# Retiming of the mixing of the three dilated-attention patterns within the dilated stage's software schedule

A Trainium2 kernel in raw Bass, reviewed for correctness before it was run.

## The reference

~~~python
import math
import jax, jax.numpy as jnp
from jax import lax
import numpy as np
D_MODEL = 1024
BATCH = 1
SEQ = 2048
DEPTH = 1
D_MIX = D_MODEL
HEAD_DIM = 64
W_A = D_MIX // 4
W_B = D_MIX // 4
W_C = D_MIX - W_A - W_B
N_HEADS_A = W_A // HEAD_DIM
N_Q_HEADS = W_C // HEAD_DIM
GQA_GROUP = 4
N_KV_HEADS = N_Q_HEADS // GQA_GROUP
KV_W = N_KV_HEADS * HEAD_DIM
CHUNK = 128
CONV_WIDTH = 31
CONV_PAD = CONV_WIDTH // 2
WINDOW = 128
BLOCK = 128
N_BUCKETS = 32
MAX_DISTANCE = 128
LN_EPS = 1e-5
NEG_INF = -1e30
DEEPNORM_ALPHA = (2 * DEPTH) ** 0.25
DEEPNORM_BETA = (8 * DEPTH) ** -0.25
SPLITS = (W_A, W_A, W_A,
          W_B, W_B, W_B,
          W_C, KV_W, KV_W, W_C)
D_IN = 3 * W_A + 3 * W_B + 2 * W_C + 2 * KV_W
def layer_norm(x, g, b):
    xf = x.astype(jnp.float32)
    mu = jnp.mean(xf, axis=-1, keepdims=True)
    var = jnp.mean(jnp.square(xf - mu), axis=-1, keepdims=True)
    y = (xf - mu) * lax.rsqrt(var + LN_EPS)
    return (y * g.astype(jnp.float32) + b.astype(jnp.float32)).astype(x.dtype)
def t5_bucket(rel):
    nb = N_BUCKETS // 2
    max_exact = nb // 2
    ret = jnp.where(rel > 0, nb, 0)
    n = jnp.abs(rel)
    nf = jnp.maximum(n, 1).astype(jnp.float32)
    large = max_exact + (jnp.log(nf / max_exact) / math.log(MAX_DISTANCE / max_exact)
                         * (nb - max_exact)).astype(jnp.int32)
    large = jnp.minimum(large, nb - 1)
    return ret + jnp.where(n < max_exact, n, large)
def band_geometry(seq):
    nblk = seq // BLOCK
    qq = jnp.arange(BLOCK)[:, None]
    kk = jnp.arange(3 * BLOCK)[None, :]
    rel = kk - BLOCK - qq
    in_window = jnp.abs(rel) <= WINDOW
    key_pos = jnp.arange(nblk)[:, None] * BLOCK - BLOCK + jnp.arange(3 * BLOCK)[None, :]
    valid = (key_pos >= 0) & (key_pos < seq)
    mask = in_window[None] & valid[:, None, :]
    return rel, mask
def mixer_spatial_gating(u, v, gate, ln_g, ln_b, w_s, b_s):
    bsz, seq, _ = u.shape
    u = jax.nn.gelu(u)
    v = layer_norm(jax.nn.gelu(v), ln_g, ln_b)
    v = v.reshape(bsz, seq // CHUNK, CHUNK, N_HEADS_A, HEAD_DIM)
    v = jnp.einsum('hij,bcjhd->bcihd', w_s, v) + b_s.T[None, None, :, :, None]
    return u * v.reshape(bsz, seq, W_A) * jax.nn.silu(gate)
def mixer_conformer_conv(a, b, gate, conv_w, conv_b, ln_g, ln_b):
    y = a * jax.nn.sigmoid(b)
    y = lax.conv_general_dilated(
        y, conv_w[:, None, :], window_strides=(1,), padding=[(CONV_PAD, CONV_PAD)],
        dimension_numbers=('NWC', 'WIO', 'NWC'), feature_group_count=W_B) + conv_b
    y = layer_norm(y, ln_g, ln_b)
    return jax.nn.silu(y) * jax.nn.silu(gate)
def mixer_window_attention(q, k, v, gate, sink, bias, mask):
    bsz, seq, _ = q.shape
    nblk = seq // BLOCK
    q = q.reshape(bsz, nblk, BLOCK, N_KV_HEADS, GQA_GROUP, HEAD_DIM)
    def band(t):
        t = t.reshape(bsz, seq, N_KV_HEADS, HEAD_DIM)
        t = jnp.pad(t, ((0, 0), (BLOCK, BLOCK), (0, 0), (0, 0)))
        t = t.reshape(bsz, nblk + 2, BLOCK, N_KV_HEADS, HEAD_DIM)
        return jnp.concatenate([t[:, :nblk], t[:, 1:nblk + 1], t[:, 2:]], axis=2)
    kb, vb = band(k), band(v)
    s = jnp.einsum('bnqkgd,bnskd->bnkgqs', q, kb).astype(jnp.float32) * (HEAD_DIM ** -0.5)
    s = jnp.where(mask[None, :, None, None], s + bias, NEG_INF)
    sk = sink.astype(jnp.float32).reshape(1, 1, N_KV_HEADS, GQA_GROUP, 1, 1)
    m = jnp.maximum(jnp.max(s, axis=-1, keepdims=True), sk)
    p = jnp.exp(s - m)
    p = p / (jnp.sum(p, axis=-1, keepdims=True) + jnp.exp(sk - m))
    o = jnp.einsum('bnkgqs,bnskd->bnqkgd', p.astype(vb.dtype), vb)
    return o.reshape(bsz, seq, W_C) * jax.nn.silu(gate)
def first_inputs(seed: int = 0) -> dict:
    key = jax.random.key(seed)
    ks = jax.random.split(key, 20)
    f32 = jnp.float32
    nrm = lambda k, shape: jax.random.normal(k, shape, f32)
    return {
        'x': nrm(ks[0], (BATCH, SEQ, D_MODEL)),
        'ln_in_g': 1.0 + 0.05 * nrm(ks[1], (D_MODEL,)),
        'ln_in_b': 0.02 * nrm(ks[2], (D_MODEL,)),
        'w_in': nrm(ks[3], (DEPTH, D_MODEL, D_IN)) * D_MODEL ** -0.5,
        'gmlp_ln_g': 1.0 + 0.05 * nrm(ks[4], (DEPTH, W_A)),
        'gmlp_ln_b': 0.02 * nrm(ks[5], (DEPTH, W_A)),
        'w_spatial': nrm(ks[6], (DEPTH, N_HEADS_A, CHUNK, CHUNK)) * CHUNK ** -0.5,
        'b_spatial': 1.0 + 0.1 * nrm(ks[7], (DEPTH, N_HEADS_A, CHUNK)),
        'conv_w': nrm(ks[8], (DEPTH, CONV_WIDTH, W_B)) * CONV_WIDTH ** -0.5,
        'conv_b': 0.02 * nrm(ks[9], (DEPTH, W_B)),
        'conv_ln_g': 1.0 + 0.05 * nrm(ks[10], (DEPTH, W_B)),
        'conv_ln_b': 0.02 * nrm(ks[11], (DEPTH, W_B)),
        'attn_sink': 0.5 * nrm(ks[12], (DEPTH, N_Q_HEADS)),
        'rel_bias': 0.5 * nrm(ks[13], (N_BUCKETS, N_Q_HEADS)),
        'w_out': nrm(ks[14], (DEPTH, D_MIX, D_MODEL)) * (D_MIX ** -0.5) * DEEPNORM_BETA,
        'post_ln_g': 1.0 + 0.05 * nrm(ks[15], (DEPTH, D_MODEL)),
        'post_ln_b': 0.02 * nrm(ks[16], (DEPTH, D_MODEL)),
    }
def first_block(x, ln_in_g, ln_in_b, w_in, gmlp_ln_g, gmlp_ln_b, w_spatial, b_spatial,
              conv_w, conv_b, conv_ln_g, conv_ln_b, attn_sink, rel_bias, w_out,
              post_ln_g, post_ln_b):
    seq = x.shape[1]
    split_points = np.cumsum(SPLITS)[:-1].tolist()
    rel, mask = band_geometry(seq)
    bias = rel_bias.astype(jnp.float32)[t5_bucket(rel)]
    bias = jnp.transpose(bias, (2, 0, 1)).reshape(N_KV_HEADS, GQA_GROUP, BLOCK, 3 * BLOCK)
    x = layer_norm(x, ln_in_g, ln_in_b)
    for l in range(DEPTH):
        h = jnp.einsum('bsd,de->bse', x, w_in[l])
        au, av, ag, ba, bb, bg, cq, ck, cv, cg = jnp.split(h, split_points, axis=-1)
        ya = mixer_spatial_gating(au, av, ag, gmlp_ln_g[l], gmlp_ln_b[l],
                                  w_spatial[l], b_spatial[l])
        yb = mixer_conformer_conv(ba, bb, bg, conv_w[l], conv_b[l],
                                  conv_ln_g[l], conv_ln_b[l])
        yc = mixer_window_attention(cq, ck, cv, cg, attn_sink[l], bias, mask)
        y = jnp.einsum('bse,ed->bsd', jnp.concatenate([ya, yb, yc], axis=-1), w_out[l])
        x = layer_norm(DEEPNORM_ALPHA * x + y, post_ln_g[l], post_ln_b[l])
    return x
ATTN_WIDTH = 3 * D_MODEL // 4
N_ATTN_HEADS = ATTN_WIDTH // HEAD_DIM
CONV_WIDTH_2 = D_MODEL - ATTN_WIDTH
MIX_WIDTH = ATTN_WIDTH + CONV_WIDTH_2
IN_WIDTH = 4 * ATTN_WIDTH + 4 * CONV_WIDTH_2
CONV_K = 3
DILATED_PATTERNS = ((128, 1), (512, 4), (2048, 16))
ROPE_THETA = 10000.0
NORM_EPS = 1e-6
def rmsnorm(x, g):
    xf = x.astype(jnp.float32)
    y = xf * lax.rsqrt(jnp.mean(xf * xf, axis=-1, keepdims=True) + NORM_EPS)
    return (y * g.astype(jnp.float32)).astype(x.dtype)
def rope(t, pos):
    half = t.shape[-1] // 2
    inv_freq = ROPE_THETA ** (-jnp.arange(half, dtype=jnp.float32) * 2.0 / t.shape[-1])
    ang = pos.astype(jnp.float32)[:, None] * inv_freq[None, :]
    cos = jnp.cos(ang)[None, :, None, :]
    sin = jnp.sin(ang)[None, :, None, :]
    tf = t.astype(jnp.float32)
    t1, t2 = tf[..., :half], tf[..., half:]
    out = jnp.concatenate([t1 * cos - t2 * sin, t2 * cos + t1 * sin], axis=-1)
    return out.astype(t.dtype)
def banded_window_attn(q, k, v, window_keys):
    N, L, H, hd = q.shape
    Lp = -(-L // BLOCK) * BLOCK
    padw = ((0, 0), (0, Lp - L), (0, 0), (0, 0))
    q, k, v = jnp.pad(q, padw), jnp.pad(k, padw), jnp.pad(v, padw)
    nb = Lp // BLOCK
    qb = q.reshape(N, nb, BLOCK, H, hd)
    kb = k.reshape(N, nb, BLOCK, H, hd)
    vb = v.reshape(N, nb, BLOCK, H, hd)
    shift = ((0, 0), (1, 0), (0, 0), (0, 0), (0, 0))
    kk = jnp.concatenate([jnp.pad(kb, shift)[:, :-1], kb], axis=2)
    vv = jnp.concatenate([jnp.pad(vb, shift)[:, :-1], vb], axis=2)
    s = jnp.einsum('nbqhd,nbkhd->nbhqk', qb, kk).astype(jnp.float32) * (hd ** -0.5)
    qi = jnp.arange(BLOCK)[:, None]
    kj = jnp.arange(2 * BLOCK)[None, :]
    dist = qi + BLOCK - kj
    key_abs = jnp.arange(nb)[:, None, None] * BLOCK + kj[None] - BLOCK
    valid = (dist >= 0)[None] & (dist <= window_keys)[None] & (key_abs >= 0)
    s = jnp.where(valid[None, :, None], s, -jnp.inf)
    m = jnp.max(s, axis=-1, keepdims=True)
    p = jnp.exp(s - m)
    den = jnp.sum(p, axis=-1, keepdims=True)
    lse = (m + jnp.log(den))[..., 0]
    o = jnp.einsum('nbhqk,nbkhd->nbqhd', (p / den).astype(v.dtype), vv)
    o = o.reshape(N, Lp, H, hd)[:, :L]
    lse = lse.transpose(0, 1, 3, 2).reshape(N, Lp, H)[:, :L]
    return o, lse
def dilated_window_attn(q, k, v, window, dilation):
    B, S, H, hd = q.shape
    L = S // dilation
    def to_res(t):
        return t.reshape(B, L, dilation, H, hd).transpose(0, 2, 1, 3, 4).reshape(B * dilation, L, H, hd)
    o, lse = banded_window_attn(to_res(q), to_res(k), to_res(v), window // dilation)
    o = o.reshape(B, dilation, L, H, hd).transpose(0, 2, 1, 3, 4).reshape(B, S, H, hd)
    lse = lse.reshape(B, dilation, L, H).transpose(0, 2, 1, 3).reshape(B, S, H)
    return o, lse
def causal_depthwise_conv(u, w):
    S = u.shape[1]
    up = jnp.pad(u, ((0, 0), (CONV_K - 1, 0), (0, 0)))
    y = up[:, 0:S] * w[0]
    for j in range(1, CONV_K):
        y = y + up[:, j:j + S] * w[j]
    return y
def second_inputs(seed: int = 0) -> dict:
    key = jax.random.key(seed)
    ks = jax.random.split(key, 6)
    x = jax.random.normal(ks[0], (BATCH, SEQ, D_MODEL), jnp.float32)
    norm_pre_g = 1.0 + 0.01 * jax.random.normal(ks[1], (D_MODEL,), jnp.float32)
    w_in = jax.random.normal(ks[2], (D_MODEL, IN_WIDTH), jnp.float32) * D_MODEL ** -0.5
    conv_w = jax.random.normal(ks[3], (CONV_K, CONV_WIDTH_2), jnp.float32) * CONV_K ** -0.5
    w_out = jax.random.normal(ks[4], (MIX_WIDTH, D_MODEL), jnp.float32) * MIX_WIDTH ** -0.5
    norm_post_g = 1.0 + 0.01 * jax.random.normal(ks[5], (D_MODEL,), jnp.float32)
    return {"x": x, "norm_pre_g": norm_pre_g, "w_in": w_in, "conv_w": conv_w,
            "w_out": w_out, "norm_post_g": norm_post_g}
def second_block(x, norm_pre_g, w_in, conv_w, w_out, norm_post_g):
    B, S, _ = x.shape
    pos = jnp.arange(S)
    for _layer in range(DEPTH):
        h = rmsnorm(x, norm_pre_g)
        z = jnp.einsum('bsd,de->bse', h, w_in)
        A, C = ATTN_WIDTH, CONV_WIDTH_2
        cuts = np.cumsum([A, A, A, A, C, C, C])
        q, k, v, g_attn, c_h, c_b, c_c, g_conv = jnp.split(z, cuts, axis=-1)
        q = rope(q.reshape(B, S, N_ATTN_HEADS, HEAD_DIM), pos)
        k = rope(k.reshape(B, S, N_ATTN_HEADS, HEAD_DIM), pos)
        v = v.reshape(B, S, N_ATTN_HEADS, HEAD_DIM)
        outs, lses = [], []
        for window, dilation in DILATED_PATTERNS:
            o_i, lse_i = dilated_window_attn(q, k, v, window, dilation)
            outs.append(o_i)
            lses.append(lse_i)
        mix_w = jax.nn.softmax(jnp.stack(lses, axis=0), axis=0)
        o = jnp.sum(mix_w[..., None] * jnp.stack(outs, axis=0).astype(jnp.float32), axis=0)
        attn_out = o.astype(x.dtype).reshape(B, S, ATTN_WIDTH) * jax.nn.silu(g_attn)
        conv_out = c_b * causal_depthwise_conv(c_c * c_h, conv_w.astype(x.dtype))
        conv_out = conv_out * jax.nn.silu(g_conv)
        mixed = jnp.concatenate([attn_out, conv_out], axis=-1)
        y = jnp.einsum('bse,ed->bsd', mixed, w_out)
        x = x + rmsnorm(y, norm_post_g)
    return x
def setup_inputs(seed=0):
    out = dict(first_inputs(seed))
    for name, value in second_inputs(seed + 1).items():
        if name != "x":
            out[name + "_2"] = value
    return out
def reference(
    x, ln_in_g, ln_in_b, w_in, gmlp_ln_g, gmlp_ln_b, w_spatial, b_spatial, conv_w, conv_b,
    conv_ln_g, conv_ln_b, attn_sink, rel_bias, w_out, post_ln_g, post_ln_b, norm_pre_g_2,
    w_in_2, conv_w_2, w_out_2, norm_post_g_2,
):
    x = first_block(
        x, ln_in_g, ln_in_b, w_in, gmlp_ln_g, gmlp_ln_b, w_spatial, b_spatial, conv_w, conv_b,
        conv_ln_g, conv_ln_b, attn_sink, rel_bias, w_out, post_ln_g, post_ln_b,
    )
    return second_block(
        x, norm_pre_g_2, w_in_2, conv_w_2, w_out_2, norm_post_g_2,
    )
_drawn_inputs = setup_inputs
def setup_inputs(seed=0):
    import zlib
    import numpy as np
    out = dict(_drawn_inputs(seed))
    spreads = {}
    factors = {'gmlp_ln_g': 7.308,
     'gmlp_ln_b': 8.0,
     'b_spatial': 3.601,
     'conv_b': 8.0,
     'conv_ln_g': 6.17,
     'conv_ln_b': 8.0,
     'attn_sink': 64.0,
     'rel_bias': 3.238,
     'norm_pre_g_2': 3.735,
     'norm_post_g_2': 46.444}
    for name, (base, spread) in spreads.items():
        noise = np.random.default_rng([zlib.crc32(name.encode()), seed]).standard_normal(out[name].shape)
        drawn = base * np.exp(spread * noise) if base else spread * noise
        out[name] = __import__('jax').numpy.asarray(drawn.astype(out[name].dtype))
    for name, factor in factors.items():
        out[name] = (out[name] * factor).astype(out[name].dtype)
    return out
~~~

## The kernel before

This version passed the check below.

Parts that the change does not touch are left out, as marked.

~~~python
import itertools
import concourse.bass as bass
from concourse import mybir
F32 = mybir.dt.float32
FR = mybir.dt.float32r
FH = mybir.dt.float16
BF = mybir.dt.bfloat16
ALU = mybir.AluOpType
ACT = mybir.ActivationFunctionType
S, D = 2048, 1024
NT = S // 128
NEG = -1e30
LN_EPS = 1e-5
RMS_EPS = 1e-6
DEEPNORM = 2 ** 0.25
PATTERNS = (1, 4, 16)
STRIPES = {1: 16, 4: 4, 16: 1}
PSCALE = 1024.0
VW = 194
PW = 132
class Sem:
    def __init__(self, h):
# ... lines 23 to 37 left out
def two_block_program(nc, A, out, ctx, stack):
    pe, act, dve, pool, sp = (Engine(e) for e in (nc.tensor, nc.scalar, nc.vector, nc.gpsimd, nc.sync))
    named, spare, handed, serial = {}, {}, {}, itertools.count()
    KEPT = ("c_first", "c_rest", "g_set", "w_in", "a_w", "d_w", "g_w", "ow0", "ow1")
    def kind_of(name):
        return name[:2] if name[:2] in ("p_", "a_", "d_", "g_", "yp") else "dma"
    def sem(name):
        if name not in named:
            kind = kind_of(name)
            old = spare.get(kind)
            named[name] = old.pop() if old else Sem(ctx.enter_context(nc.semaphore(f"{name}_{next(serial)}")))
# ... lines 49 to 52 left out
    def begin():
        for name, s in list(named.items()):
            s.base = s.n
            kind = kind_of(name)
# ... lines 57 to 67 left out
    def scratch(name, shape, dt=F32):
        return nc.dram_tensor("scr_" + name, shape, dt, kind="Internal").ap()
    def f(ap):
        return ap.bitcast(F32)
    def sb(name, shape, dt=F32, scope=ctx):
        return scope.enter_context(nc.sbuf_tensor(name, shape, dt))
    def sbs(name, n, shape, dt=F32, scope=ctx):
        return [sb(f"{name}{i}", shape, dt, scope) for i in range(n)]
    banks = [ctx.enter_context(nc.psum_tensor(f"bank{i}", [128, 512], F32)) for i in range(8)]
# ... lines 77 to 98 left out
    FIRST, REST = (c_first, 48), (c_rest, 128)
    POWER = (g_set, 1)
# ... lines 101 to 115 left out
    def products(dst, a, b, n):
        ins = None
        for k in range(n):
            (ah, al), (bh, bl) = a(k), b(k)
# ... lines 120 to 182 left out
    STEPS = {"f": (("f", 0), ("f", 1)), "n": (("n", 0), ("n", 1)), "fv": (("f", 0), ("v", 0))}
# ... lines 184 to 187 left out
    def norm_stage(tag, scope, src, gain, shift, gain_ready, x_ready, late, xh, xl, keep, wts, outs, heads, ones):
# ... lines 189 to 245 left out
        def dve_scale(g):
# ... lines 247 to 256 left out
            if keep:
                m_out, r_out = mu_in[:, 4 * g:4 * g + 4], rs_in[:, 4 * g:4 * g + 4]
                nc.vector.tensor_copy(m_out, mean).then_inc(*d_st.up())
                nc.vector.tensor_scalar(r_out, var, LN_EPS, None, ALU.add).then_inc(*d_st.up())
            else:
                r_out = rs[:]
# ... lines 263 to 265 left out
                dve.wait_ge(*d_st.now())
                nc.vector.tensor_scalar(r_out, r_out, RMS_EPS, None, ALU.add).then_inc(*d_st.up())
            dve.wait_ge(*d_st.now())
            dve.wait_ge(*g_pw.at(g + 1))
            for t in range(4):
                if keep:
                    nc.vector.tensor_scalar(xs[t][:], xs[t][:], m_out[:, t:t + 1], r_out[:, t:t + 1], ALU.subtract, ALU.mult).then_inc(*d_sc.up())
                else:
                    nc.vector.tensor_scalar(xs[t][:], xs[t][:], r_out[:, t:t + 1], None, ALU.mult).then_inc(*d_sc.up())
        def pool_power(g):
            r_out = rs_in[:, 4 * g:4 * g + 4] if keep else rs[:]
# ... lines 277 to 298 left out
        def act_program():
            take_over(act)
            for item in work:
                if item[0] == "load" and wts.chunks[item[1]]["fast"]:
                    wts.act_hi(item[1])
                elif item[0] == "turn":
                    g = item[1]
                    for k in range(8):
# ... lines 307 to 309 left out
                        act.wait_ge(*gain_ready)
                        bias = {} if shift is None else {"bias": shift[:, k:k + 1]}
                        nc.scalar.activation(xf[m % 2][:], bank[:], ACT.Identity, scale=gain[:, k:k + 1], **bias).then_inc(*a_turn.up())
                        act.wait_ge(*a_turn.now())
# ... lines 314 to 612 left out
    def spatial_stage(scope, wts, first, xh, xl):
# ... lines 614 to 628 left out
        LAST = {"ws": 1, "sp": 3, "cb": 2}
        def advance():
            for piece in list(open_):
                work.append(tuple(piece))
                piece[2] += 1
# ... lines 634 to 730 left out
        def dve_moments(src, m):
# ... lines 732 to 739 left out
            dve.wait_ge(*d_st.now())
            nc.vector.tensor_scalar(rs[k][:, :, 0], mv[k][:, :, 1], LN_EPS, None, ALU.add).then_inc(*d_st.up())
        def dve_normalise(dst, src, m):
            k = m % 4
# ... lines 744 to 846 left out
    class OutWeights:
        def __init__(self, tag, scope, w, width, bufs, hi, lo):
# ... lines 849 to 851 left out
            self.dma = sems("ow", bufs)
            self.dma0, self.lo_sem, self.lo0, self.per = [s.n for s in self.dma], None, 0, 0
        def cols(self, c):
            return slice(self.width * c, self.width * c + self.width)
# ... lines 856 to 866 left out
    def window_stage(scope, Y, wo_hi, wo_lo):
# ... lines 868 to 884 left out
        N = 8 * NT
# ... lines 886 to 965 left out
        def dve_program():
            dve.wait_ge(*REST)
            nc.vector.tensor_scalar(nsink[:], sink[:], -1.0, None, ALU.mult).then_inc(*d_ns.up())
            for s in range(N + 6):
                u = s
# ... lines 971 to 992 left out
                if 0 <= u < N and units[u]["h"] == 7:
# ... lines 994 to 1000 left out
                    dve.wait_ge(*d_nm.now())
                    nc.vector.tensor_scalar(m[:, 3, :], m[:, 3, :], 0.5 / PSCALE, None, ALU.mult).then_inc(*d_nm.up())
                    dve.wait_ge(*d_nm.now())
                    dve.wait_ge(*p_o.at(u + 1))
# ... lines 1005 to 1054 left out
    def project_stage(scope, Y, wo):
# ... lines 1056 to 1121 left out
        def dve_program():
# ... lines 1123 to 1125 left out
            for n in range(NT):
# ... lines 1127 to 1142 left out
                dve.wait_ge(*d_st.now())
                nc.vector.tensor_scalar(rs[:, k:k + 1], mv[:, k, 1:2], LN_EPS, None, ALU.add).then_inc(*d_st.up())
            dve_finish(NT - 1)
        def pool_residual(n):
# ... lines 1147 to 1151 left out
        def pool_program():
            pool.wait_ge(*c_in.at(64))
            for n in ("g", "b"):
                nc.gpsimd.tensor_scalar(bc[n][:], bc[n][:], DEEPNORM, None, ALU.mult).then_inc(*g_bc.up())
            pool_residual(0)
            pool_residual(1)
# ... lines 1158 to 1192 left out
    def rope_stage(scope, wts, first, xh, xl):
# ... lines 1194 to 1207 left out
        N = len(tiles)
# ... lines 1209 to 1258 left out
                if m % 8 == 0:
                    wts.sp_load(first + m // 8 + 1)
                if m >= 2:
                    sp_store(m - 2)
                sp.wait_ge(*a_q.at(m + 1))
                sp.wait_ge(*d_rp.at(3 * (m - 1)))
                for p in range(0, 128, 32):
                    nc.sync.dma_start(qr[m % 2][p:p + 32, :], qf[m % 3][p ^ 32:(p ^ 32) + 32, :]).then_inc(*r_in[m % 2].up(16))
            sp_store(N - 2)
            sp_store(N - 1)
        sp_program()
        pool_program()
        dve_program()
        act_program()
        pe_program()
    def gate_stage(scope, wts, first, xh, xl):
        begin()
        s_out, h_out, l_out = sems("sf", 3), sems("sh", 2), sems("sl", 2)
        p_mm = sem("p_mm")
        a_hc, a_t, a_bh = sem("a_hc"), sem("a_t"), sem("a_bh")
        d_z, d_hc, d_cv, d_bg, d_bs, d_bl, d_si = (sem("d_" + n) for n in ("z", "hc", "cv", "bg", "bs", "bl", "si"))
        fbuf, tbuf = sbs("s3s", 3, [128, 512], F32, scope), sbs("s3st", 2, [128, 512], F32, scope)
        hbuf, lbuf = sbs("s3sh", 2, [128, 512], FR, scope), sbs("s3sl", 2, [128, 512], FR, scope)
        uin, acc = sb("uin", [128, 18, 128], scope=scope), sb("acc2", [128, S], scope=scope)
        taps = uin[:].rearrange("p r l -> p (r l)")
        kinds = (("hc", 0), ("bg", 0), ("gate", 0), ("hc", 1), ("bg", 1), ("gate", 1), ("gate", 2))
        bk, tiles, t_n, t_free = Banks(range(8)), [], 0, [(p_mm, 0)] * 2
        count = dict.fromkeys(("ha", "hd", "ba", "bt", "gate"), 0)
        for n, (what, c) in enumerate(kinds):
            for g in range(4):
                for kind, step in STEPS[wts.chunks[first + n]["kind"]]:
                    i = index_of(kind, step, g)
                    key = {"hc": "ha" if i < 4 else "hd", "bg": "ba" if i < 4 else "bt", "gate": "gate"}[what]
                    count[key] += 1
                    k = count[key]
                    freed = {"ha": a_hc.at(k), "hd": d_hc.at(k), "ba": d_bg.at(k), "bt": d_bs.at(2 * k - 1), "gate": d_si.at(k)}[key]
                    x = dict(n=n, what=key, c=c, g=g, kind=kind, step=step, i=i, k=k, mm=len(tiles) + 1, bank=bk.take(freed))
                    if key in ("bt", "gate"):
                        x["t"], x["t_before"], x["tk"] = t_n % 2, t_free[t_n % 2], t_n + 1
                        t_free[t_n % 2] = d_bl.at(k) if key == "bt" else d_si.at(k)
                        t_n += 1
                    tiles.append(x)
            wts.spent[first + n] = p_mm.at(len(tiles))
        def pe_program():
            for x in tiles:
                bank, before = x["bank"]
                pe.wait_ge(*wts.ready[first + x["n"]])
                pe.wait_ge(*before)
                pe_dense(x["kind"], x["step"], x["g"], first + x["n"], wts, xh, xl, bank).then_inc(*p_mm.up())
        def act_program():
            for x in tiles:
                bank, what, k = x["bank"][0], x["what"], x["k"]
                if what == "ha":
                    i4 = 4 * (x["i"] % 4)
                    act.wait_ge(*p_mm.at(x["mm"]))
                    act.wait_ge(*d_cv.at(3 * x["c"]))
                    nc.scalar.activation(uin[:, 2 + i4:6 + i4, :], bank[:].rearrange("p (r l) -> p r l", r=4), ACT.Copy).then_inc(*a_hc.up())
                elif what in ("bt", "gate"):
                    act.wait_ge(*p_mm.at(x["mm"]))
                    act.wait_ge(*x["t_before"])
                    nc.scalar.activation(tbuf[x["t"]][:], bank[:], ACT.Tanh, scale=0.5).then_inc(*a_t.up())
                    if what == "bt":
                        act.wait_ge(*d_bs.at(2 * k))
                        act.wait_ge(*h_out[(k - 1) % 2].at(16 * ((k - 1) // 2)))
                        act.wait_ge(*d_bl.at(k - 2))
                        nc.scalar.activation(hbuf[(k - 1) % 2][:], tbuf[x["t"]][:], ACT.Copy).then_inc(*a_bh.up())
        def dve_program():
            for x in tiles:
                bank, what, k, c = x["bank"][0], x["what"], x["k"], x["c"]
                s = 512 * (x["i"] % 4)
                if what == "ha" and x["i"] == 0:
                    dve.wait_ge(*d_cv.at(3 * c))
                    nc.vector.memset(uin[:, 0:2, 0:1], 0.0).then_inc(*d_z.up())
                elif what == "hd":
                    dve.wait_ge(*p_mm.at(x["mm"]))
                    dve.wait_ge(*a_hc.at(k))
                    i4 = 4 * (x["i"] % 4)
                    own = uin[:, 2 + i4:6 + i4, :]
                    nc.vector.tensor_tensor(own, bank[:].rearrange("p (r l) -> p r l", r=4), own, ALU.mult).then_inc(*d_hc.up())
                    if x["i"] == 7:
                        dve.wait_ge(*d_hc.now())
                        dve.wait_ge(*d_z.now())
                        nc.vector.tensor_copy(uin[:, 0:2, 1:128], uin[:, 16:18, 0:127]).then_inc(*d_z.up())
                        dve.wait_ge(*d_z.now())
                        dve.wait_ge(*REST)
                        dve.wait_ge(*d_bl.at(4 * c))
                        nc.vector.tensor_scalar(acc[:], taps[:, 0:S], cw2[:, c, 0:1], None, ALU.mult).then_inc(*d_cv.up())
                        for m in range(1, 3):
                            dve.wait_ge(*d_cv.now())
                            nc.vector.scalar_tensor_tensor(acc[:], taps[:, 128 * m:128 * m + S], cw2[:, c, m:m + 1], acc[:], ALU.mult, ALU.add).then_inc(*d_cv.up())
                elif what == "ba":
                    dve.wait_ge(*p_mm.at(x["mm"]))
                    dve.wait_ge(*d_cv.at(3 * c + 3))
                    nc.vector.tensor_tensor(acc[:, s:s + 512], bank[:], acc[:, s:s + 512], ALU.mult).then_inc(*d_bg.up())
                elif what == "bt":
                    tb, hb, lb = tbuf[x["t"]], hbuf[(k - 1) % 2], lbuf[(k - 1) % 2]
                    dve.wait_ge(*a_t.at(x["tk"]))
                    nc.vector.scalar_tensor_tensor(tb[:], tb[:], 1.0, bank[:], ALU.add, ALU.mult).then_inc(*d_bs.up())
                    dve.wait_ge(*d_bs.now())
                    dve.wait_ge(*d_bg.at(k))
                    nc.vector.scalar_tensor_tensor(tb[:], tb[:], 0.5, acc[:, s:s + 512], ALU.mult, ALU.mult).then_inc(*d_bs.up())
                    dve.wait_ge(*a_bh.at(k))
                    dve.wait_ge(*l_out[(k - 1) % 2].at(16 * ((k - 1) // 2)))
                    nc.vector.scalar_tensor_tensor(lb[:], tb[:], 1.0, f(hb[:]), ALU.mult, ALU.subtract).then_inc(*d_bl.up())
                elif what == "gate":
                    dve.wait_ge(*a_t.at(x["tk"]))
                    dve.wait_ge(*s_out[(k - 1) % 3].at(16 * ((k - 1) // 3)))
                    nc.vector.scalar_tensor_tensor(fbuf[(k - 1) % 3][:], tbuf[x["t"]][:], 1.0, bank[:], ALU.add, ALU.mult).then_inc(*d_si.up())
        def pool_program():
            for n in range(len(kinds) - 1):
                wts.pool_split(first + n + 1)
        def sp_program():
            for m, x in enumerate(tiles):
                if m % 8 == 0 and first + m // 8 + 1 < len(wts.chunks):
                    wts.sp_load(first + m // 8 + 1)
                k, c = x["k"], x["c"]
                if x["what"] == "bt":
                    s, b = slice(512 * (x["i"] % 4), 512 * (x["i"] % 4) + 512), (k - 1) % 2
                    sp.wait_ge(*a_bh.at(k))
                    nc.sync.dma_start(c2h[128 * c:128 * c + 128, s], f(hbuf[b][:])).then_inc(*h_out[b].up(16))
                    sp.wait_ge(*d_bl.at(k))
                    nc.sync.dma_start(c2l[128 * c:128 * c + 128, s], f(lbuf[b][:])).then_inc(*l_out[b].up(16))
                elif x["what"] == "gate":
                    b = (k - 1) % 3
                    sp.wait_ge(*d_si.at(k))
                    nc.sync.dma_start(natural(sg2, 256 * c, x["i"]), fbuf[b][:].rearrange("p (u c) -> p u c", u=2)).then_inc(*s_out[b].up(16))
        sp_program()
        pool_program()
        dve_program()
        act_program()
        pe_program()
    def dilated_stage(late_scope, out_dst):
        begin()
        kept = sbs("kept", 2, [128, NT, PW], F32, late_scope)
        part_rows = sbs("prow", 2, [128, NT, PW], F32, late_scope)
        cm, gt = sbs("cm", 2, [128, 4, 2, PW], F32, late_scope), sbs("gt", 2, [128, 4, 128], F32, late_scope)
        ce, cd = sbs("ce", 2, [128, 4, 4, 2], F32, late_scope), sbs("cd", 2, [128, 4, 4, 2], F32, late_scope)
        wp = OutWeights("wp", late_scope, A["w_out_2"], 256, 2, None, None)
        scope = stack().__enter__()
        qk = [[sb(f"qk{n}{i}", [128, S], FR, scope) for n in ("qA", "qB", "kA", "kB", "l")] for i in range(2)]
        qd = [sbs(f"qd{i}", 2, [128, 4, 128], FR, scope) for i in range(3)]
        vr = sbs("v2", 2, [128, 16, 2 * VW], BF, scope)
        sm, pr = sbs("s2m", 3, [128, 2, 256], F32, scope), sbs("p2r", 4, [128, 2, 256], F32, scope)
        pth, ptl = sbs("p2h", 3, [128, 512], FH, scope), sbs("p2l", 3, [128, 512], FH, scope)
        mask = {d: sb(f"mask{d}", [128, 256], scope=scope) for d in PATTERNS}
        m_in, qk_in, q0_in, v_in, o_out = sem("ld0"), sems("qk", 2), sems("qk0", 4), sems("v2", 2), sems("ob", 2)
        cm_in, g_in, yp, yo = sems("cm", 2), sems("gt", 2), sems("yp", 2), sems("yo", 2)
        p_s, p_pt, p_o = sem("p_s"), sem("p_pt"), sem("p_o")
        a_ph, a_ex, a_row, a_mix = sem("a_ph"), sem("a_ex"), sem("a_row"), sem("a_mix")
        d_mx, d_pl, d_row, d_min, d_rec, d_mix, d_mask = (sem("d_" + n) for n in ("mx", "pl", "row", "min", "rec", "mix", "mask"))
        g_q, g_mix = sem("g_q"), sem("g_mix")
        ORDER = PATTERNS[::-1]
        pairs = [(j, d) for j in range(6) for d in (ORDER if j < 5 else ORDER[::-1])]
        N = 16 * len(pairs)
        units = []
        for n, (j, d) in enumerate(pairs):
            nb = NT // d
            for g in range(16):
                r, b = g // nb, g % nb
                nk = 2 if b else 1
                units.append(dict(n=n, j=j, d=d, g=g, r=r, b=b, nk=nk, w=128 * nk, v0=r * nb + b - nk + 1))
        fours = [u for u in range(0, N, 4) if units[u]["d"] < 16]
        for n, u in enumerate(fours):
            for x in units[u:u + 4]:
                x["of4"] = n
        work, later, mixing, n_mix = [], [], [], 0
        mixes, mixed = [], {}
        def mix(j, quarter, final, delay, by, list_):
            t = len(mixes)
            mixes.append(dict(j=j, q=quarter, final=final, by=by, t=t))
            mixing.append([t, [None] * delay + ["A"] + [None] * (3 if j < 5 else 0) + list("BCDEFG")])
        def mix_on(most, list_):
            for entry in mixing[:most]:
                part_ = entry[1].pop(0)
                if part_:
                    list_.append(("mix", entry[0], part_))
                if part_ == "G":
                    mixed[mixes[entry[0]]["j"], mixes[entry[0]]["q"]] = entry[0]
                if not entry[1]:
                    mixing.remove(entry)
        pair_parts, loading = [], []
        work += [("pair", 0, 4, k) for k in range(10)] + [("values", 0)] + [("pair", 0, 4, k) for k in range(10, 40)]
        def step(s):
            if s < N:
                work.append(("scores", s))
            if 0 <= s - 4 < N:
                work.append(("turn", s - 4))
            if 0 <= s - 1 < N:
                work.append(("exps", s - 1))
            if 0 <= s - 4 < N:
                work.append(("rest", s - 4))
            if 0 <= s - 6 < N:
                work.append(("gather", s - 6))
                x = units[s - 6]
                j, d, g = x["j"], x["d"], x["g"]
                if g == 15 and d == 1 and j < 5:
                    for quarter in range(4):
                        mix(j, quarter, quarter == 3, 9 * quarter, "pool", work)
                if j == 5 and d == 16 and g % 4 == 3:
                    mix(j, g // 4, False, 0, "pool" if g == 3 else "dve", work)
        for s in range(N):
            n, g = s // 16, s % 16
            j, d = pairs[n]
            step(s)
            mix_on(2 if (j, d) == (5, 16) else 4, work)
            if g == 6 and n + 1 < len(pairs):
                work.append(("values", n + 1))
            if s % 2 == 0 and s - s % 4 + 8 in fours:
                work.append(("reorder", s - s % 4 + 8, s % 4 // 2))
            if g == 7 and d == 16:
                loading = [("pair", j + 1, 1, k) for k in range(10)] if j + 1 < 6 else []
            if (j, d, g) == (5, 4, 0):
                work += [("weights", 0), ("weights", 1)]
            if (g + 16 * ORDER.index(d) if d > 1 else 0) >= 8 and g % 2 == 0 and loading:
                work.append(loading.pop(0))
        for s in range(N, N + 6):
            step(s)
        def fetch_on(s_):
            while (5, s_ // 4) not in mixed:
                mix_on(2, later)
            later.append(("fetch", s_))
        fetch_on(0)
        fetch_on(1)
        later += [("split", 0), ("split", 1), ("turn_out", 0), ("split", 2), ("split", 3)]
        for n in range(NT):
            if n + 1 < NT:
                later.append(("turn_out", n + 1))
            if n > 0:
                later.append(("finish", n - 1))
            if n + 2 < NT:
                fetch_on(n + 2)
            later.append(("project", n))
            mix_on(2, later)
            mix_on(2, later)
        later.append(("finish", NT - 1))
        tbk, obk = Banks([4, 5]), Banks([6, 7])
        s_before = bank_free[0:4]
        bank_free[0:4] = [d_mx.at(2 * N)] * 4
        ob_n, ob_free, parts_at = [0, 0], [], {}
        n_ob, n_row, row_at, o_bank, values_at, v_n = 0, [0, 0], {}, None, {}, [0, 0]
        after, mix_n, stored, y_n = {}, {"pool": 0, "dve": 0}, {}, {"pool": [0, 0], "dve": [0, 0]}
        mix_order, min_n, act_n = {}, 0, 0
        OPS = {"B": 3, "D": 5, "F": 4, "G": 6}
        for item in work + later:
            if item[0] == "scores":
                x = units[item[1]]
                u = item[1]
                x["s"] = [banks[u // 2 % 2 * 2 + hh][:, 256 * (u % 2):256 * (u % 2) + x["w"]] for hh in range(2)]
                x["s_before"] = s_before if u < 4 else [d_mx.at(2 * (u - 4) + 4)]
                if x["d"] < 16:
                    n_ob += x["g"] == 0
                    x["ob"] = n_ob - 1
                    if x["g"] == 0:
                        ob_free.append(o_out[x["ob"] % 2].at(ob_n[x["ob"] % 2]))
                        ob_n[x["ob"] % 2] += 16 * STRIPES[x["d"]]
                        parts_at.setdefault(x["j"], []).append(o_out[x["ob"] % 2].at(ob_n[x["ob"] % 2]))
            elif item[0] == "turn":
                units[item[1]]["t"] = tbk.take(d_pl.at(item[1] + 1))
            elif item[0] == "gather":
                x = units[item[1]]
                if x["g"] % 2 == 0:
                    on_act = x["d"] < 16 and x["g"] % 4 == 2
                    n_row[not on_act] += 1
                    o_bank = obk.take(a_row.at(n_row[0]) if on_act else d_row.at(n_row[1]))
                x["o"], x["row_by"], x["rows"] = o_bank, on_act, (a_row.at(n_row[0]), d_row.at(n_row[1]))
            elif item[0] == "values":
                n = item[1]
                v_n[n % 2] += 16 * STRIPES[pairs[n][1]]
                values_at[n] = v_in[n % 2].at(v_n[n % 2])
            elif item[0] == "mix":
                m, part_ = mixes[item[1]], item[2]
                if part_ == "A":
                    m["slot"], m["k"] = len(mix_order) % 2, len(mix_order)
                    mix_order[len(mix_order)] = item[1]
                elif part_ == "B":
                    min_n += 1
                    m["min"] = min_n
                if part_ in OPS:
                    mix_n[m["by"]] += OPS[part_]
                    after[item[1], part_] = (g_mix if m["by"] == "pool" else d_mix).at(mix_n[m["by"]])
                if part_ == "G":
                    y_n[m["by"]][m["slot"]] += 16
                    stored[item[1]] = (yp if m["by"] == "pool" else yo)[m["slot"]].at(y_n[m["by"]][m["slot"]])
        mix_of = {(m["j"], m["q"]): m["t"] for m in mixes}
        def blocks(x, d):
            return x.rearrange("p (r t l) -> p t r l", t=NT, l=8 * d)
        def stripes(x, d):
            return x.rearrange("(r t l) c -> r l t c", t=NT, l=8 * d)
        def before_row(x):
            if x["d"] == 16:
                return after[mix_of[x["j"] - 2, 3], "G"] if x["j"] >= 2 else d_mx.at(0)
            return ob_free[x["ob"]]
        def out_of(x):
            return kept[x["j"] % 2] if x["d"] == 16 else part_rows[x["ob"] % 2]
        def row_of(x):
            return out_of(x)[:, x["g"], :]
        def rows_of(x):
            return out_of(x)[:, x["g"] - 1:x["g"] + 1, 0:130]
        def own_rows(m):
            n = next(n for n, p in enumerate(pairs) if p == (m["j"], 16))
            return 16 * n + (15 if m["j"] < 5 else 4 * m["q"] + 3)
        def mix_views(m):
            c, k = cm[m["slot"]], m["slot"]
            src = [kept[m["j"] % 2][:, 4 * m["q"]:4 * m["q"] + 4, :], c[:, :, 0, :], c[:, :, 1, :]]
            heads = [x[:, :, 0:130].rearrange("p t (h c) -> p t h c", h=2) for x in src]
            return src, heads, ce[k][:, 3], [ce[k][:, n] for n in range(3)], cd[k]
        def mix_ops(eng, e, m, part_, done):
            src, heads, M, E, cdk = mix_views(m)
            t = m["t"]
            if part_ == "B":
                eng.wait_ge(*d_min.at(2 * m["min"]))
                for n in range(3):
                    e.tensor_tensor(E[n], M, src[n][:, :, 130:132], ALU.subtract).then_inc(*done.up())
            elif part_ == "D":
                eng.wait_ge(*a_mix.at(m["min"]))
                for n in range(3):
                    e.tensor_tensor(cdk[:, n], E[n], heads[n][:, :, :, 64], ALU.mult).then_inc(*done.up())
                eng.wait_ge(*done.now())
                e.tensor_tensor(M, cdk[:, 0], cdk[:, 1], ALU.add).then_inc(*done.up())
                eng.wait_ge(*done.now())
                e.tensor_tensor(M, M, cdk[:, 2], ALU.add).then_inc(*done.up())
            elif part_ == "F":
                eng.wait_ge(*d_rec.at(m["min"]))
                e.tensor_scalar(M, M, 0.5, None, ALU.mult).then_inc(*done.up())
                eng.wait_ge(*done.now())
                for n in range(3):
                    e.tensor_tensor(cdk[:, n], E[n], M, ALU.mult).then_inc(*done.up())
            elif part_ == "G":
                eng.wait_ge(*done.now())
                V = [h[:, :, :, 0:64] for h in heads]
                for n in range(3):
                    e.tensor_tensor(V[n], V[n], cdk[:, n].unsqueeze(3).to_broadcast([128, 4, 2, 64]), ALU.mult).then_inc(*done.up())
                eng.wait_ge(*done.now())
                e.tensor_tensor(V[0], V[0], V[1], ALU.add).then_inc(*done.up())
                eng.wait_ge(*done.now())
                e.tensor_tensor(V[0], V[0], V[2], ALU.add).then_inc(*done.up())
                gv = gt[m["slot"]][:].rearrange("p t (h c) -> p t h c", h=2)
                eng.wait_ge(*done.now())
                eng.wait_ge(*g_in[m["slot"]].at(16 * (m["k"] // 2 + 1)))
                e.tensor_tensor(gv, V[0], gv, ALU.mult).then_inc(*done.up())
        def mix_dst(m):
            return y2[512 * m["q"]:512 * m["q"] + 512, 128 * m["j"]:128 * m["j"] + 128].rearrange("(t p) c -> p t c", p=128)
        def pe_unit(item):
            if item[0] == "scores" and item[1] % 2 == 0:
                two = units[item[1]:item[1] + 2]
                x = two[1]
                j, d, buf = x["j"], x["d"], qk[x["j"] % 2]
                if j == 0:
                    for c in range(x["g"] // 4 + 1 if d == 16 else 4):
                        pe.wait_ge(*q0_in[c].at(160))
                else:
                    pe.wait_ge(*qk_in[j % 2].at(160 * ((j + 1) // 2)))
                if d < 16:
                    pe.wait_ge(*g_q.at(2 * (x["of4"] + 1)))
                for before in two[0]["s_before"]:
                    pe.wait_ge(*before)
                for x in two:
                    for second in (False, True):
                        for hh in range(2):
                            g, k0 = x["g"], x["g"] - x["nk"] + 1
                            dst = x["s"][hh].rearrange("p (t r l) -> p t r l", t=x["nk"], l=8 * d)
                            q = buf[hh][:, 128 * g:128 * g + 128] if d == 16 else qd[x["of4"] % 3][hh][:, g % 4, :]
                            own = slice(64 * hh, 64 * hh + 64)
                            if second:
                                ins = nc.tensor.matmul(dst, q[own], blocks(buf[4][:], d)[own, k0:g + 1], start=False, stop=True)
                            else:
                                nc.tensor.matmul(dst, q, blocks(buf[2 + hh][:], d)[:, k0:g + 1], start=True, stop=False)
                ins.then_inc(*p_s.up(2))
# ... lines 1627 to 1655 left out
        def act_unit(item):
# ... lines 1657 to 1668 left out
            elif item[0] == "gather":
                u, x = item[1], units[item[1]]
                if x["g"] % 2 == 1 and x["row_by"]:
                    act.wait_ge(*p_o.at(u + 1))
                    act.wait_ge(*before_row(x))
                    nc.scalar.activation(rows_of(x), x["o"][0][:, 0:260].rearrange("p (g c) -> p g c", g=2), ACT.Copy).then_inc(*a_row.up())
            elif item[0] == "mix" and item[2] == "C":
                m = mixes[item[1]]
                act.wait_ge(*after[item[1], "B"])
                nc.scalar.activation(ce[m["slot"]][:, 0:3], ce[m["slot"]][:, 0:3], ACT.Exp).then_inc(*a_mix.up())
        def dve_unit(item):
# ... lines 1680 to 1694 left out
            elif item[0] == "gather":
                u, x = item[1], units[item[1]]
                if x["g"] % 2 == 1 and not x["row_by"]:
                    dve.wait_ge(*p_o.at(u + 1))
                    dve.wait_ge(*before_row(x))
                    nc.vector.tensor_copy(rows_of(x), x["o"][0][:, 0:260].rearrange("p (g c) -> p g c", g=2)).then_inc(*d_row.up())
            elif item[0] == "mix":
                m, part_ = mixes[item[1]], item[2]
                src, _, M, _, _ = mix_views(m)
# ... lines 1704 to 1718 left out
        def pool_unit(item):
            if item[0] == "reorder":
# ... lines 1721 to 1727 left out
                nc.gpsimd.tensor_copy(qd[n % 3][hh][:].rearrange("p t (r l) -> p t r l", l=8 * d), blocks(qk[j % 2][hh][:], d)[:, g:g + 4]).then_inc(*g_q.up())
            elif item[0] == "mix":
                m = mixes[item[1]]
                if m["by"] == "pool" and item[2] in OPS:
# ... lines 1732 to 1735 left out
        def sp_unit(item):
# ... lines 1737 to 1761 left out
            elif item[0] == "gather":
                u, x = item[1], units[item[1]]
                j, d, g = x["j"], x["d"], x["g"]
                if g == 15 and d < 16:
# ... lines 1766 to 1768 left out
                    for r in range(STRIPES[d]):
                        nc.sync.dma_start(stripes(part[d][j], d)[r], out_of(x)[8 * d * r:8 * d * r + 8 * d, :, :]).then_inc(*o_out[x["ob"] % 2].up(16))
            elif item[0] == "mix" and item[2] == "A":
                m = mixes[item[1]]
                j, q, k, slot = m["j"], m["q"], m["k"], m["slot"]
# ... lines 1774 to 1782 left out
                nc.sync.dma_start(gt[slot][:], sg2[rows, 128 * j:128 * j + 128].rearrange("(t p) c -> p t c", p=128)).then_inc(*g_in[slot].up(16))
            elif item[0] == "mix" and item[2] == "G" and mixes[item[1]]["by"] == "dve":
                m = mixes[item[1]]
                sp.wait_ge(*after[item[1], "G"])
# ... lines 1787 to 1798 left out
        wait_all(hand_over([g_mix, *yp, *cm_in, *g_in]))
        scope.__exit__(None, None, None)
        with stack() as sc:
            wp.hi, wp.lo = (sb("wp" + n, [128, 8, D], FR, sc) for n in "hl")
# ... lines 1803 to 1856 left out
            def dve_out(item):
# ... lines 1858 to 1867 left out
                elif item[0] == "project":
# ... lines 1869 to 1873 left out
                    dve.wait_ge(*d_s2.now())
                    nc.vector.tensor_scalar(s[:, 2:3], s[:, 2:3], 1.0 / D, None, ALU.mult).then_inc(*d_s2.up())
                    dve.wait_ge(*d_s2.now())
                    nc.vector.tensor_scalar(s[:, 3:4], s[:, 2:3], RMS_EPS, None, ALU.add).then_inc(*d_s2.up())
                elif item[0] == "finish":
                    n = item[1]
# ... lines 1880 to 1949 left out
    AU, AV, AG, BA, BB, BG, CQ, CK, CV, CG = 0, 256, 512, 768, 1024, 1280, 1536, 2048, 2176, 2304
# ... lines 1951 to 1978 left out
    with stack() as s1:
        Y = sb("Y", [128, NT, 512], scope=s1)
# ... lines 1981 to 1994 left out
    with stack() as sc:
        xh, xl = sb("xh2", [128, 8, S], FR, sc), sb("xl2", [128, 8, S], FR, sc)
        wts = Weights("w2", sc, A["w_in_2"], chunks2)
        with stack() as s2:
            norm_stage("b", s2, x1, g2T, None, REST, x1_done, True, xh, xl, False, wts, [values(c) for c in range(3)], (2, 4), True)
            wait_all(hand_over())
        with stack() as s2:
# ... lines 2002 to 2007 left out
_INS = ["x", "ln_in_g", "ln_in_b", "w_in", "gmlp_ln_g", "gmlp_ln_b", "w_spatial", "b_spatial", "conv_w", "conv_b",
        "conv_ln_g", "conv_ln_b", "attn_sink", "rel_bias", "w_out", "post_ln_g", "post_ln_b", "norm_pre_g_2",
        "w_in_2", "conv_w_2", "w_out_2", "norm_post_g_2"]
def _constants():
    import numpy as np
    f32 = np.float32
    c = {"c_ident": np.eye(128, dtype=f32), "c_flip": np.ascontiguousarray(np.eye(128, dtype=f32)[::-1])}
    q, k = np.arange(128)[:, None], np.arange(256)[None, :]
    dist = q + 128 - k
    c["c_mask2"] = np.where((dist >= 0) & (dist <= 128), f32(0), f32(-NEG)).astype(f32)
# ... lines 2018 to 2020 left out
    bucket = np.where(rel > 0, 16, 0) + np.where(n < 8, n, large)
    c["c_onehot"] = (bucket[None, :] == np.arange(32)[:, None]).astype(f32)
    c["c_window"] = np.broadcast_to(np.where(n <= 128, f32(0), f32(NEG)), (8, 512)).astype(f32).copy()
    inv = f32(10000.0) ** (-np.arange(32, dtype=f32) * f32(2.0) / f32(64))
    ang = (np.arange(S, dtype=f32)[:, None] * inv[None, :].astype(f32)).astype(f32)
    c["c_cos"] = np.ascontiguousarray(np.tile(np.cos(ang).T, (4, 1)).astype(f32))
    c["c_sin"] = np.ascontiguousarray(np.concatenate([-np.sin(ang).T, np.sin(ang).T] * 2).astype(f32))
    return c
def kernel(**inputs):
# ... lines 2030 to 2037 left out
    for name, a in {**given, **_constants()}.items():
        arrays[f"in_{name}"] = a
        args[name] = nc.dram_tensor(f"in_{name}", a.shape, _mybir.dt.from_np(a.dtype), kind="ExternalInput").ap()
    out = nc.dram_tensor("out_0", (1, S, D), F32, kind="ExternalOutput").ap()
# ... lines 2042 to 2046 left out
~~~

## The change

The change gives the loads of each mix more time before the arithmetic that consumes them. For the first five head pairs, ten empty steps now stand between the load part "A" and the first arithmetic part "B", instead of three. The four quarters of a head pair start at steps 4, 12, 20 and 28 after its last gather, instead of 0, 9, 18 and 27. Engines should then wait less for the strided loads, while the two mix slots still alternate.

~~~diff
--- before.py
+++ after.py
@@ -1425,9 +1425,9 @@
         mixes, mixed = [], {}
         def mix(j, quarter, final, delay, by, list_):
             t = len(mixes)
             mixes.append(dict(j=j, q=quarter, final=final, by=by, t=t))
-            mixing.append([t, [None] * delay + ["A"] + [None] * (3 if j < 5 else 0) + list("BCDEFG")])
+            mixing.append([t, [None] * delay + ["A"] + [None] * (10 if j < 5 else 0) + list("BCDEFG")])
         def mix_on(most, list_):
             for entry in mixing[:most]:
                 part_ = entry[1].pop(0)
                 if part_:
@@ -1452,9 +1452,9 @@
                 x = units[s - 6]
                 j, d, g = x["j"], x["d"], x["g"]
                 if g == 15 and d == 1 and j < 5:
                     for quarter in range(4):
-                        mix(j, quarter, quarter == 3, 9 * quarter, "pool", work)
+                        mix(j, quarter, quarter == 3, 4 + 8 * quarter, "pool", work)
                 if j == 5 and d == 16 and g % 4 == 3:
                     mix(j, g // 4, False, 0, "pool" if g == 3 else "dve", work)
         for s in range(N):
             n, g = s // 16, s % 16
~~~

## The check

The check is the build for the chip, then a run in the instruction-level simulator with its race detector on. The run must end, and the outputs must be finite and agree with the reference within bounds. The ways it can end:

A. it passes
B. a data race: two accesses to the same memory (SBUF, PSUM or DRAM) that nothing orders, a PSUM bank conflict among them
C. a semaphore race: a wait that different increments can meet, or an increment or clear that is not ordered with a wait and can change what the wait sees
D. deadlock or hang: instructions wait on each other for ever, whether the build finds the cycle, the simulator stops, or the run times out
E. NaN or inf turns up in an output or on the way
F. wrong values: finite, but they differ from the reference by more than the check allows
G. a read of memory that was never written or still holds another tile's data, or an access out of bounds
H. the build refuses the kernel: no space, an operand or instruction that the hardware rules do not allow, or a check of the builder such as low-precision accumulation
I. the chip stops the program with an error

## The review, before the run

The change edits only the lists in `mixing`. Semaphore targets (`after`, `stored`, `m["min"]`) are recomputed by walking `work + later`, so the risk is list order: an in-order engine must not wait for something that sits behind its own wait.

**Head pairs 0 to 3.** The mixes are created at step s0 = 48j+53. Quarter q has A at s0+4+8q, B at s0+15+8q and G at s0+20+8q.
- Slots are `len(mix_order) % 2`, so quarter q+2 reuses q's slot. Its A falls in the same step as q's G, but `mix_on` visits the older entry first, so G precedes A. Safe.
- `kept` is rewritten for pair j+2. `before_row` waits for quarter 3's G, at 48j+97. Safe.
- The `part_rows` stores precede every A that reads them, and a larger delay only helps. Safe.
- B, C and E keep one common order, so `d_min`, `a_mix` and `d_rec` indexed by `m["min"]` stay right. This also holds where (5,0) passes (4,3), with B at 283 and 286.
- Shapes, dtypes, PSUM banks and arithmetic are untouched.

**The tail, j = 4.** Here s0 = 245, and from step 272 only `mix_on(2, ...)` runs.
- Quarters 1 and 2 occupy both places at 272 and 273, so quarter 3 stalls for two steps.
- (4,3) then has A at 275, B at 286 and C at 287.
- (5,0) has A at 282 and F at 287.
- The loop ends at s = 287, and steps 288 to 293 call only `step`.

Before the change, (4,3) reached G at 281 and (5,0) at 287, so every pool mix ended inside `work`. Now D, E, F, G of (4,3) and G of (5,0) spill into `later`, behind `wait_all(hand_over([g_mix, *yp, *cm_in, *g_in]))`.

`later` then runs:
- `fetch_on(0)` emits D(4,3) and G(5,0).
- After project(0) come E(4,3), A(5,1), F(4,3), B(5,1).
- Next come turn_out(2), finish(0), fetch(3), project(1).
- Only then come G(4,3) and C(5,1).

(4,3) is k = 19 and (5,1) is k = 21, so both use slot 1. **A(5,1) now precedes the G that frees its slot.** The bookkeeping in `mix_order` and `stored` implies that SP's A waits for the store of mix k-2. That part of `sp_unit` is not shown.

With that wait, the engines stand as follows:
- SP sits at A(5,1) until Pool has run G(4,3) and stored it.
- DVE runs E(4,3), then B(5,1), which needs the `cm` load that SP has not issued. It cannot reach project(1).
- Pool must pass project(1) before G(4,3). The final norm's DVE code stops at `s[:, 2:3], RMS_EPS, None, ALU.add`. As in `pool_power`, the inverse root then presumably runs on Pool, waiting for DVE's project(1).

That closes a cycle: SP waits for Pool, Pool for DVE, DVE for SP. The Trainium skill's architecture page says each engine has its own instruction stream, synchronised only by semaphores, so nothing can step around it.

There is a second route to the same end. No pool mix previously lived in `later`, so Pool's program there may ignore "mix" items. Then D, F, G of (4,3) and G of (5,0) are never emitted, and the `g_mix` and `yp` targets are never reached. fetch(0), which should need (5,0) stored, or A(5,1) then hangs.

It passes only if Pool handles mixes in `later` and has no DVE-dependent work at project(1), for example if the power sits under "finish". A race needs a missing slot wait. With the wait present, the writes to `ce`, `cd`, `cm` and `gt` are ordered.

Least trusted place: A(5,1) against G(4,3) across the `work`/`later` boundary.

A 13%, B 4%, C 2%, D 76%, E 1%, F 2%, G 1%, H 1%, I 0%.

Forecast: D

## The result

The version deadlocked.

~~~text
DeadlockException: Deadlock detected!
simulate(): machine quiescent with 21 timeline(s) still parked — deadlock:
  core 0 I-33275: parked on SemWait { wait: SyncWait { sync_type: semaphore, id: 145, ant_name: Some("g_fn_45"), wait_mode: sem_ge_imm, wait_value: Some(412), wait_reg: None }, receive_overhead_ns: 0 }
  core 0 I-33433: parked on SemWait { wait: SyncWait { sync_type: semaphore, id: 167, ant_name: Some("d_y2_67"), wait_mode: sem_ge_imm, wait_value: Some(2), wait_reg: None }, receive_overhead_ns: 8 }
  core 0 I-33548: parked on SemWait { wait: SyncWait { sync_type: semaphore, id: 130, ant_name: Some("ld3_30"), wait_mode: sem_ge_imm, wait_value: Some(560), wait_reg: None }, receive_overhead_ns: 11 }
  core 0 I-33904: parked on SemWait { wait: SyncWait { sync_type: semaphore, id: 124, ant_name: Some("d_sc_24"), wait_mode: sem_ge_imm, wait_value: Some(300), wait_reg: None }, receive_overhead_ns: 8 }
  core 0 I-33906: parked on DeviceAcquire { device: Engine { engine: Activation, component: WAIT_STAGE }, role: OTHER, parts: DeviceParts { mask: 65535, mode: 0 } }
  core 0 I-33908: parked on DeviceAcquire { device: Engine { engine: Activation, component: WAIT_STAGE }, role: OTHER, parts: DeviceParts { mask: 65535, mode: 0 } }
  core 0 I-33910: parked on DeviceAcquire { device: Engine { engine: Activation, component: WAIT_STAGE }, role: OTHER, parts: DeviceParts { mask: 65535, mode: 0 } }
  core 0 I-33912: parked on DeviceAcquire { device: Engine { engine: Activation, component: WAIT_STAGE }, role: OTHER, parts: DeviceParts { mask: 65535, mode: 0 } }
  core 0 I-34185: parked on DeviceAcquire { device: Engine { engine: PE, component: WAIT_STAGE }, role: OTHER, parts: DeviceParts { mask: 65535, mode: 0 } }
  core 0 I-34185: parked on SemWait { wait: SyncWait { sync_type: semaphore, id: 138, ant_name: Some("b12_38"), wait_mode: sem_ge_imm, wait_value: Some(96), wait_reg: None }, receive_overhead_ns: 29 }
  core 0 I-34186: parked on DeviceAcquire { device: Engine { engine: PE, component: WAIT_STAGE }, role: OTHER, parts: DeviceParts { mask: 65535, mode: 0 } }
  core 0 I-34187: parked on DeviceAcquire { device: Engine { engine: PE, component: WAIT_STAGE }, role: OTHER, parts: DeviceParts { mask: 65535, mode: 0 } }
  core 0 I-34188: parked on DeviceAcquire { device: Engine { engine: PE, component: WAIT_STAGE }, role: OTHER, parts: DeviceParts { mask: 65535, mode: 0 } }
  core 0 I-34189: parked on DeviceAcquire { device: Engine { engine: PE, component: WAIT_STAGE }, role: OTHER, parts: DeviceParts { mask: 65535, mode: 0 } }
[cut]
~~~

## The repair

A later version passed the same check. Against the failing version:

~~~diff
--- before.py
+++ after.py
@@ -1420,19 +1420,19 @@
         fours = [u for u in range(0, N, 4) if units[u]["d"] < 16]
         for n, u in enumerate(fours):
             for x in units[u:u + 4]:
                 x["of4"] = n
         work, later, mixing, n_mix = [], [], [], 0
         mixes, mixed = [], {}
         def mix(j, quarter, final, delay, by, list_):
             t = len(mixes)
             mixes.append(dict(j=j, q=quarter, final=final, by=by, t=t))
-            mixing.append([t, [None] * delay + ["A"] + [None] * (10 if j < 5 else 0) + list("BCDEFG")])
+            mixing.append([t, [None] * delay + ["A"] + [None] * (8 if j < 5 else 0) + list("BCDEFG")])
         def mix_on(most, list_):
             for entry in mixing[:most]:
                 part_ = entry[1].pop(0)
                 if part_:
                     list_.append(("mix", entry[0], part_))
                 if part_ == "G":
                     mixed[mixes[entry[0]]["j"], mixes[entry[0]]["q"]] = entry[0]
                 if not entry[1]:
                     mixing.remove(entry)
@@ -1447,19 +1447,19 @@
                 work.append(("exps", s - 1))
             if 0 <= s - 4 < N:
                 work.append(("rest", s - 4))
             if 0 <= s - 6 < N:
                 work.append(("gather", s - 6))
                 x = units[s - 6]
                 j, d, g = x["j"], x["d"], x["g"]
                 if g == 15 and d == 1 and j < 5:
                     for quarter in range(4):
-                        mix(j, quarter, quarter == 3, 4 + 8 * quarter, "pool", work)
+                        mix(j, quarter, quarter == 3, 3 + 7 * quarter, "pool", work)
                 if j == 5 and d == 16 and g % 4 == 3:
                     mix(j, g // 4, False, 0, "pool" if g == 3 else "dve", work)
         for s in range(N):
             n, g = s // 16, s % 16
             j, d = pairs[n]
             step(s)
             mix_on(2 if (j, d) == (5, 16) else 4, work)
             if g == 6 and n + 1 < len(pairs):
                 work.append(("values", n + 1))
~~~

## Which parts matter

Each of these was run through the same check:

- only the part of the repair at lines 1429 to 1429 (from `mixing.append([t, [None] * delay + ["A"] + [None] * (10 if j < 5 else `) of the failing version: passed the check
- only the part of the repair at lines 1456 to 1456 (from `mix(j, quarter, quarter == 3, 4 + 8 * quarter, "pool", work)`) of the failing version: passed the check

## Why

**The lines.** The fault lies in two list lengths together: `[None] * (10 if j < 5 else 0)` and `mix(j, quarter, quarter == 3, 4 + 8 * quarter, "pool", work)`. Write (j,q) for a mix.

**The count.** The j = 4 mixes are created at s = 245. From s = 272 only `mix_on(2, ...)` runs. (4,1) ends at 273, so (4,3) stalls at 272 and 273. It then has A at 275, B at 286 and C at 287. (5,0) runs A to F at 282 to 287. `work` gets no further mix parts after that, so D, E, F, G of (4,3) and G of (5,0) fall into `later`.

There `fetch_on(0)` emits D(4,3) and G(5,0). The order then continues: fetch(0) to fetch(2), project(0), E(4,3), A(5,1), F(4,3), B(5,1), turn_out(2), finish(0), fetch(3), project(1), G(4,3), C(5,1). As numbers 19 and 21 in `mix_order`, (4,3) and (5,1) share slot 1. A(5,1) therefore stands ahead of the G that frees its slot.

**The message.** As far as printed, `sem` reuses a semaphore only within the kind that `kind_of` gives, so a `p_`, `a_`, `d_` or `g_` prefix still tells the producing engine, and another name a DMA, even where the names are old. The rows name Activation and PE for the later instructions. If the tail emits its programs in the order of the other stages (SP, Pool, DVE, ACT, PE), the first three waits belong to SP, Pool and DVE:

- SP at A(5,1) waits for Pool: `g_fn_45` at 412. G(4,3) is Pool's last mix part, and 21 mixes of 18 operations give 378. This fits if the semaphore's base was 34, which is not printed.
- Pool waits for DVE: `d_y2_67` at 2. For the cycle to close, this must stand before G(4,3) in Pool's order, most likely in finish(0) or project(1).
- DVE at B(5,1) waits for a load: `ld3_30` at 560. That load would be in A(5,1), which SP has not passed. DVE's finish(0) and project(1) come after B(5,1).

That closes the cycle. ACT's `d_sc_24` wait and PE's `b12_38` wait are consistent with being held up behind DVE and SP; their exact items are not shown.

**The repair.** Either line alone passed, so each suffices and neither is idle.

- Line 1429 alone (8 empty steps, delays 4+8q): (4,1) ends at 271, so (4,3) never stalls. G(4,3) and G(5,0) both fall at 287. A(5,1) comes in `later`.
- Line 1456 alone (10 empty steps, delays 3+7q): G(4,3) is at 285, A(5,1) at 286, G(5,0) at 287.
- Both: G(4,3) is at 283, A(5,1) at 285, G(5,0) at 287.

In each case every Pool mix ends inside `work`, and G(4,3) precedes A(5,1). That removes the cycle rather than silencing the check. It stays a matter of list lengths, because nothing in `mix_on` enforces it.

The run of line 1456 alone also shows that an A ahead of its freeing G is not fatal by itself. There (4,2) has A at 262 and (4,0) has G at 264, in the same slot, and the run passed. The deadlock also needs the freeing G to depend, here by inference through Pool and DVE, on something that SP is holding back.

**Not settled.** The waits in SP's part A, in DVE's part B and in the tail programs are left out above, so the three engine assignments are inferred. All passing versions both keep Pool mixes out of `later` and put G(4,3) before A(5,1); no run separates the two.

## On a chip

It should hang on a chip too: SP, Pool and DVE each run their own instruction stream in order, and the semaphore waits form a cycle that nothing else can release. This rests on the Trainium skill's hang-debugging page, which names an unsatisfiable set of semaphore waits as a cause of kernel hangs, on the list order counted from the code, and on the engine assignments inferred from the message.

## The review in hindsight

The review was right. The deciding step was simulating `mix_on` past s = 272, with the two-step stall of (4,3), and carrying the remainder into `later`: "**A(5,1) now precedes the G that frees its slot.**" It then placed the other engines and named the cycle SP, Pool, DVE, SP. The first three waits in the message (a `g_` name, a `d_` name, a DMA name) match that cycle if the programs are emitted in the usual order.

Its second route, Pool ignoring mix items in `later`, fits less well. There SP would be expected to stop at fetch(0) on a `yp` semaphore, and DVE no later than E(4,3), whereas the first wait in the message is on a `g_` semaphore. The review offered it only as an alternative.

## What to carry to other kernels

When delays in a hand-made software schedule change, replay the queue to its end with the service limit of each phase, and list which parts spill past a phase boundary. For each reused slot, compare the position of the next load with that of the step that frees it. If the load comes first, follow the freeing step's waits through every engine: the inversion passed here where nothing led back to the loading engine, and deadlocked where a chain did.
